# A change to a kernel

A Trainium2 kernel in Tile for eight cores. Each change is traced through the code before it is run; then its result is given, and at the end why.

## The inputs

From the reference program:

~~~python
D_MODEL = 1024
BATCH = 1
SEQ = 2048
DEPTH = 2
GRID_W = 64
CTX_LEN = 256
EPS = 1e-6
GDN_QK_HEADS = 8
GDN_V_HEADS = 16
GDN_HEAD_DIM = 128
GDN_QK_W = GDN_QK_HEADS * GDN_HEAD_DIM
GDN_V_W = GDN_V_HEADS * GDN_HEAD_DIM
GDN_QKV_W = 2 * GDN_QK_W + GDN_V_W
GDN_IN_W = GDN_QKV_W + GDN_V_W + 4 * GDN_V_HEADS
GDN_CHUNK = 64
LRU_W = D_MODEL
LRU_BLOCKS = 4
LRU_BS = LRU_W // LRU_BLOCKS
RG_C = 8.0
CONV_W = 4
CONV_LEFT = 2
N_GDN = (DEPTH + 1) // 2
N_LRU = DEPTH // 2
kernel_name = "hybrid_gdn_rglru_prefix_dit"
~~~

The reference program's inputs, by name, type and shape, before any split over the cores:

~~~text
x: bfloat16 [1, 2048, 1024]
c: bfloat16 [1, 1024]
ctx: bfloat16 [1, 256, 1024]
c_ctx: bfloat16 [1024]
mod_w: bfloat16 [2, 1024, 3072]
mod_b: bfloat16 [2, 3072]
norm_g: bfloat16 [2, 1024]
gdn_w_in: bfloat16 [1, 1024, 6208]
gdn_conv: bfloat16 [1, 4, 4096]
gdn_a_log: bfloat16 [1, 2, 16]
gdn_dt_bias: bfloat16 [1, 2, 16]
gdn_norm_g: bfloat16 [1, 128]
gdn_w_out: bfloat16 [1, 2048, 1024]
lru_w_in: bfloat16 [1, 1024, 2048]
lru_conv_w: bfloat16 [1, 4, 1024]
lru_conv_b: bfloat16 [1, 1024]
lru_w_r: bfloat16 [1, 2, 4, 256, 256]
lru_b_r: bfloat16 [1, 2, 1024]
lru_w_i: bfloat16 [1, 2, 4, 256, 256]
lru_b_i: bfloat16 [1, 2, 1024]
lru_lambda: bfloat16 [1, 2, 1024]
lru_w_out: bfloat16 [1, 1024, 1024]
final_g: bfloat16 [1024]
~~~

## The kernel

This version passes the check below. Parts that the changes do not touch are left out, as marked.

~~~python
import numpy as np
import ml_dtypes
import concourse.bass as bass
from concourse import mybir
BF = mybir.dt.bfloat16
F = mybir.dt.float32
ACT = mybir.ActivationFunctionType
OP = mybir.AluOpType
ALL = ("core_a", "core_b", "hbm")
RG = [list(range(8))]
EPS = 1e-6
NCH = 18
HALO = 259
OWN = 294
def input_shard_spec():
    return {"mod_w": (None, None, ALL), "mod_b": (None, ALL)}
NQB = 2
def _bwd_chunk(n):
    return 1 - n if n < 2 else 19 - n
def _rev(t, a, b):
    return t[:, b : (a - 1 if a else None) : -1]
def kernel(tc, ins, outs):
    nc = tc.nc
    PS = bass.MemoryType.PSUM
    bf = ml_dtypes.bfloat16
    out_dram = outs[0][0]
    pid = nc.sync.partition_id()
    r = np.arange(128)
    eye = np.eye(128)
    mneg = np.zeros((128, 4, 128))
    mneg[:, 0:2] = np.where(r[None, :] >= r[:, None], 0.0, -30000.0)[:, None]
    mneg[:, 2:4] = np.where(r[None, :] <= r[:, None], 0.0, -30000.0)[:, None]
    off = np.where((r[:, None] // 32) != (r[None, :] // 32), 1.0, 0.0)
    ndiag = -(1.0 - eye)
    esel3 = np.zeros((128, 36))
    esel2 = np.zeros((128, 36))
    for j in range(36):
        esel3[[j, 36 + j, 72 + j], j] = 1.0
        esel2[[j, 36 + j], j] = 1.0
    off16 = np.where(((r[:, None] // 32) == (r[None, :] // 32)) & ((r[:, None] // 16) != (r[None, :] // 16)), 1.0, 0.0)
    i16 = np.tile(np.eye(16).reshape(1, 256), (128, 1))
    cb = np.concatenate([eye, mneg.reshape(128, 512), off, ndiag, esel3, esel2, i16, off16], axis=1).astype(bf)
    cb_d = nc.inline_tensor(cb, name="cb")
    triF = (r[:, None] <= r[None, :]).astype(np.float32)
    triB = (r[:, None] >= r[None, :]).astype(np.float32)
    cf_d = nc.inline_tensor(np.concatenate([triF, triB], axis=1).astype(np.float32), name="cf")
    own = np.zeros((8, 34), dtype=np.float32)
    for p in range(8):
        own[p, 0] = 1.0 if p > 0 else 0.0
        own[p, 1] = 1.0 if p < 7 else 0.0
        own[p, 2 + 7 + p] = 1.0
        own[p, 18 + 7 + (7 - p)] = 1.0
    own_d = nc.inline_tensor(own, name="own")
    from contextlib import ExitStack
    es = ExitStack()
    cp = es.enter_context(tc.tile_pool(name="const", bufs=1))
    psA = es.enter_context(tc.tile_pool(name="psA", bufs=5, space=PS))
    psS = es.enter_context(tc.tile_pool(name="psS", bufs=3, space=PS))
    def PA(dt=F, n=512):
        return psA.tile([128, n], dt, name="pa", tag="pa")
    def PG():
        return psA.tile([128, 4, 128], F, name="pg", tag="pa")
    def PSq():
        return psS.tile([128, 4, 128], F, name="pq", tag="pq")
    cbt = cp.tile([128, cb.shape[1]], BF, name="cbt")
    IDN = cbt[:, 0:128]
    MNEG = cbt[:, 128:640].rearrange("p (a b) -> p a b", a=4)
    OFF = cbt[:, 640:768]
    NDIAG = cbt[:, 768:896]
    E3 = cbt[:, 896:932]
    E2 = cbt[:, 932:968]
    cft = cp.tile([128, 256], F, name="cft")
    TRIF, TRIB = cft[:, 0:128], cft[:, 128:256]
    I16 = cbt[:, 968:1224].rearrange("p (a b) -> p a b", a=16)
    OFF16 = cbt[:, 1224:1352]
    ones_f = cp.tile([128, 128], F, name="ones_f")
    nc.vector.memset(ones_f[:], 1.0)
    ones_b = cp.tile([128, 128], BF, name="ones_b")
    nc.vector.memset(ones_b[:], 1.0)
    epst = cp.tile([128, 1], F, name="epst")
    nc.vector.memset(epst[:], EPS)
    onec = cp.tile([128, 1], F, name="onec")
    nc.vector.memset(onec[:], 1.0)
    eps_on = cp.tile([128, 1], F, name="eps_on")
    nc.vector.memset(eps_on[:], 512.0 * EPS * 4.0 * EPS)
    powc = cp.tile([128, 18], F, name="powc")
    nc.gpsimd.memset(powc[:], -0.5)
    powh = cp.tile([128, 18], F, name="powh")
    nc.gpsimd.memset(powh[:], 0.5)
    P0 = cp.tile([128, 128], BF, name="P0")
    P1 = cp.tile([128, 128], BF, name="P1")
    P2 = cp.tile([128, 128], BF, name="P2")
    nc.vector.memset(P0[:], 0.0)
    nc.gpsimd.memset(P1[0:32, :], 0.0)
    nc.gpsimd.memset(P2[:], 0.0)
    def rows(src):
        return src.rearrange("a (b p) -> (a b) p", p=128)
    nc.scalar.dma_start(out=P0[0:8, :], in_=rows(ins["c"][:]))
# ... lines 99 to 102 left out
    Pm = cp.tile([128, 256], F, name="Pm")
    Pc = cp.tile([128, 128], F, name="Pc")
# ... lines 105 to 107 left out
    kk_p = es.enter_context(tc.tile_pool(name="kk", bufs=1))
    o_acc = kk_p.tile([128, NCH, 2, 128], BF, name="o_acc", tag="kA")
    zs = kk_p.tile([128, 2, NCH * 128], BF, name="zs", tag="kB")
    qT = kk_p.tile([128, NCH, 128], BF, name="qT", tag="kC")
    xT = kk_p.tile([128, 8, OWN], BF, name="xT")
    g4 = kk_p.tile([128, NCH, 4], F, name="g4")
    lw = es.enter_context(tc.tile_pool(name="lw", bufs=1))
    es1 = ExitStack()
    gp = es1.enter_context(tc.tile_pool(name="gdn", bufs=1))
    kvt = gp.tile([128, NCH, 3, 128], BF, name="kvt")
    ktok = kvt[:, :, 0, :]
    vtok = kvt[:, :, 1:3, :]
    kkf = gp.tile([128, NCH, 128], BF, name="kkf")
    kk16 = gp.tile([128, NCH, 128], BF, name="kk16")
    kko = gp.tile([128, NCH, 128], BF, name="kko")
    kqs = gp.tile([128, NCH, 128], BF, name="kqs")
    rk2 = gp.tile([128, NCH], F, name="rk2")
    qbd = []
    for i in range(NQB):
        t = gp.tile([128, 16, 2, 128], BF, name=f"qbd{i}")
        nc.gpsimd.memset(t[:], 0.0)
        qbd.append(t)
    Sst = [gp.tile([128, 4, 128], BF, name=f"S{i}") for i in range(2)]
    nc.vector.memset(Sst[0][:], 0.0)
    gcT3 = gp.tile([128, 2, 128], BF, name="gcT3")
    nsT3 = gp.tile([128, 2, 128], BF, name="nsT3")
    egT = gp.tile([128, 128], BF, name="egT")
    neg_eg = gp.tile([128, NCH, 4], F, name="neg_eg")
    kds = gp.tile([128, NCH, 4], F, name="kds")
    glx = gp.tile([128, NCH, 4], F, name="glx")
    es2 = ExitStack()
    wp = es2.enter_context(tc.tile_pool(name="win", bufs=1, side="right"))
    Wg = lw.tile([128, 8, 768], BF, name="Wg", tag="Wg")
    Wab = wp.tile([128, 8, 64], BF, name="Wab")
    irk = wp.tile([128, NCH], F, name="irk")
    Wsel = wp.tile([128, 8, 4, 2], BF, name="Wsel")
    win = ins["gdn_w_in"][0].rearrange("(k p) c -> p k c", p=128)
    hT = lw.tile([128, 8, NCH * 128], BF, name="hT", tag="big")
    diag0 = wp.tile([128, 4, 4, 128], BF, name="diag0")
    es3 = ExitStack()
    xp = es3.enter_context(tc.tile_pool(name="xp", bufs=3))
    xl = ins["x"][0].rearrange("(n p) d -> p n d", p=128)
    xts = {}
    def load_x(c0, nb):
        xt = xp.tile([128, 4, 1024], BF, name="xt", tag="xt")
        src = ins["ctx"][0].rearrange("(n p) d -> p n d", p=128) if c0 == 0 else xl[:, c0 - 2 : c0 - 2 + nb]
        nc.sync.dma_start(out=xt[:, 0:nb], in_=src)
        xts[c0] = xt
    modws = []
    for l in range(2):
        modw = xp.tile([128, 8, 384], BF, name=f"modw{l}", bufs=1)
# ... lines 159 to 162 left out
    sct = cp.tile([128, 16], F, name="sct")
    nc.scalar.activation(sct[:], Pc[:, 0:16], ACT.Tanh, scale=0.5)
    sc2 = cp.tile([128, 16], F, name="sc2")
    nc.vector.scalar_tensor_tensor(sc2[:], sct[:], 1.0, Pc[:, 0:16], OP.add, OP.mult)
    scb = cp.tile([128, 8, 2], BF, name="scb")
# ... lines 168 to 176 left out
    mymod = cp.tile([128, 3, 2, 2], F, name="mymod")
    mb = Pc[:, 16:22].rearrange("p (l t) -> p t l", l=2).unsqueeze(3).broadcast_to([128, 3, 2, 2])
    mmi = nc.vector.tensor_tensor(mymod[:], pmod[:, 0:12].rearrange("p (t l v) -> p t l v", t=3, l=2), mb, OP.add)
    modall = cp.tile([128, 8, 12], F, name="modall")
    mymod_f = mymod[:].rearrange("p t l v -> p (t l v)")
    with tc.collective(replica_groups=RG, shared_outs=[modall[:]], sems=1) as cc:
        (recv,) = cc.sems
        inc = cc.remote_dma_broadcast_einops(modall[:], mymod_f, remote_sem=recv, repeat="R p f -> S p R f")
        cc.wait_inc(recv, inc, acquire=[modall[:]])
    with tc.issue_after(mmi.ins):
        nc.vector.memset(Wg[:, :, 0:1], 0.0)
# ... lines 188 to 206 left out
    owt = cp.tile([128, 34], F, name="owt")
    nc.sync.dma_start(out=owt[:], in_=own_d[bass.ds(pid, 1), :].broadcast_to([128, 34]))
    dtb = cp.tile([128, 4], BF, name="dtb")
    alg = cp.tile([128, 4], BF, name="alg")
# ... lines 211 to 213 left out
    MOD = modall[:].rearrange("p R (t q) -> p (R t) q", t=3)
    Gm = cp.tile([128, 8, 4], F, name="Gm")
# ... lines 216 to 218 left out
    def SHIFT(l, v, m):
        return MOD[:, m, 2 * l + v : 2 * l + v + 1]
    def SCALE(l, v, m):
        return Gm[:, m, 2 * l + v : 2 * l + v + 1]
    def GATE(l, v, m):
        return MOD[:, 16 + m, 2 * l + v : 2 * l + v + 1]
    def param_T(i, P):
        pt = PA(BF, 1024)
        nc.tensor.transpose(pt[:, 0:128], P[:], IDN)
        nc.vector.tensor_copy(Pm[:, i * 128 : i * 128 + 128], pt[:, 0:128])
    ssq = wp.tile([128, NCH], F, name="ssq")
    rst = wp.tile([128, NCH], F, name="rst")
    jp = es3.enter_context(tc.tile_pool(name="junk", bufs=1))
    rp = es2.enter_context(tc.tile_pool(name="raw", bufs=2, side="right"))
    def hblk(blk):
# ... lines 234 to 238 left out
        for c in blk:
            if c % 2 == 0:
                jk = jp.tile([128, 1024], BF, name="jk")
                nc.scalar.activation(jk[:], xt[:, c - c0], ACT.Square, accum_out=ssq[:, c : c + 1])
            else:
                jk = jp.tile([128, 1024], BF, name="jk2")
# ... lines 245 to 263 left out
    def inproj(chunks, early=False):
        def PI(dt=F, n=512):
            if early:
                return psS.tile([128, n], dt, name="pi", tag="pq")
            return PA(dt, n)
# ... lines 269 to 273 left out
        raw = rp.tile([128, 4, 387], BF, name="raw")
# ... lines 275 to 285 left out
        vT = rp.tile([128, 2, 384], BF, name="vT")
        kT = rp.tile([128, 3, 128], BF, name="kT")
        for m in (1, 2, 3, 0):
# ... lines 289 to 291 left out
            th = rp.tile([128, 384], BF, name="th")
# ... lines 293 to 301 left out
        for i, c in enumerate(chunks):
# ... lines 303 to 306 left out
            jk = rp.tile([128, 128], BF, name="jks")
            sk = rp.tile([128, 1], F, name="sk")
# ... lines 309 to 323 left out
    def zproj(chunks):
        c0, n = chunks[0], len(chunks) * 128
        t0 = c0 * 128
        for m in range(2):
            ps = PA()
            for k in range(8):
                nc.tensor.matmul(ps[:, 0:n], lhsT=Wg[:, k, 512 + m * 128 : 640 + m * 128], rhs=hT[:, k, t0 : t0 + n], start=(k == 0), stop=(k == 7))
            th = rp.tile([128, 384], BF, name="th")
            tanhs.append(nc.scalar.activation(th[:, 0:n], ps[:, 0:n], ACT.Tanh, scale=0.5))
            nc.vector.scalar_tensor_tensor(zs[:, m, t0 : t0 + n], th[:, 0:n], 1.0, ps[:, 0:n], OP.add, OP.mult)
            nc.vector.tensor_scalar(zs[:, m, t0 : t0 + n], zs[:, m, t0 : t0 + n], ngh[:], None, OP.mult)
            yield
    Ds = {}
    GN = ((0, 2), (2, 4), (6, 4), (10, 4), (14, 4))
# ... lines 338 to 342 left out
    def d_free(g):
        return g < 3 or (GN[g - 3][0] + GN[g - 3][1] - 1) in s0_done
    def both(a, b):
        la = lb = True
        while la or lb:
            la = la and next(a, "end") != "end"
            lb = lb and next(b, "end") != "end"
            yield
    def dpart(g):
# ... lines 352 to 354 left out
        D = dp.tile([128, 4, 4, 128], BF, name="D", bufs=3)
# ... lines 356 to 366 left out
    def vpart(g):
        n0, G = GN[g]
        D = Ds[g]
        vdf = dp.tile([128, 4, G, 32], BF, name="vdf", tag="vdf")
        vdb = dp.tile([128, 2, G, 32], BF, name="vdb", tag="vdb")
# ... lines 372 to 379 left out
        A = 4 * G
        scr1 = nc.dram_tensor(f"scr1_{g}", [A, 4, 32, 32], BF)
        scr2 = nc.dram_tensor(f"scr2_{g}", [8, A, 2, 16, 16], BF)
# ... lines 383 to 385 left out
        NB = 8 * A
        xin = dp.tile([128, 16, 16], BF, name="xin")
# ... lines 388 to 392 left out
    def back(g, eng):
        xin, scr2 = xins[g]
        NB = 32 * GN[g][1]
        X = dp.tile([128, 16, 16], F, name="X")
        tmp = dp.tile([128, 16, 16], F, name="tmp")
# ... lines 398 to 404 left out
        xo = dp.tile([128, 2, 16, 16], BF, name="xo")
        hb = NB // 2
        XT = X[:].rearrange("p a b -> p b a")
# ... lines 408 to 414 left out
    def group_a(g, eng):
        yield from dpart(g)
        yield from vpart(g)
        yield from back(g, eng)
    def idle(k):
        for _ in range(k):
            yield
    def until(f):
        while not f():
            yield
    v_done = set()
    def mark(g):
        v_done.add(g)
        yield
    def back2(g):
        yield from back(g, nc.gpsimd)
    def group_b(g):
        A = 4 * GN[g][1]
        qb = qbd[g % NQB]
        for i in range(8):
            q = slice(16 * i, 16 * i + 16)
            nc.sync.dma_start(out=qb[q, 0:A].rearrange("p a m c -> p (a m) c")[:, :, q], in_=scrs[g][i].rearrange("a m r c -> r (a m) c"))
    def pair(t, n):
        a, b = n, _bwd_chunk(n)
        st = b - a
        e = b + (1 if st > 0 else -1)
        return t[:, a : (e if e >= 0 else None) : st]
    def step(g, n):
        n0, G = GN[g]
        i = n - n0
        D = Ds[g]
# ... lines 446 to 451 left out
        def d4(t):
            return t.rearrange("p (d h) c -> p d h c", d=2)
        def b4(t):
            return pair(t, n).unsqueeze(2).broadcast_to([128, 2, 2, 128])
        Ot = sq.tile([128, 4, 128], BF, name="Ot")
        Vo = sq.tile([128, 4, 128], BF, name="Vo")
        Pt = sq.tile([128, 4, 128], BF, name="Pt", bufs=3)
# ... lines 459 to 465 left out
        zt = sq.tile([128, 4, 128], BF, name="zt")
        nc.scalar.copy(zt[:], pz[:])
        Ke = sq.tile([128, 4, 128], BF, name="Ke")
# ... lines 469 to 475 left out
        QT = sq.tile([128, 4, 128], BF, name="QT")
# ... lines 477 to 483 left out
        Qd = sq.tile([128, 4, 128], BF, name="Qd")
        nc.vector.tensor_tensor(Qd[:], pz3[:], Q16, OP.add)
        kds2 = sq.tile([128, 4], F, name="kds2")
        nc.vector.tensor_tensor(kds2[:].rearrange("p (d h) -> p d h", d=2), kds[:, n].rearrange("p (d h) -> p d h", d=2), pair(rk2, n).unsqueeze(2).broadcast_to([128, 2, 2]), OP.mult)
        Kd = sq.tile([128, 4, 128], BF, name="Kd", bufs=3)
        nc.gpsimd.tensor_tensor(d4(Kd[:]), b4(ktok), kds2[:].rearrange("p (d h) -> p d h", d=2).unsqueeze(3).broadcast_to([128, 2, 2, 128]), OP.mult)
        yield
        ebc = sq.tile([128, 4, 128], BF, name="ebc")
        nc.sync.dma_start(out=ebc[:].rearrange("p s t -> p (s t)"), in_=eg_d[n : n + 1].rearrange("n s t -> n (s t)").broadcast_to([128, 512]))
        py = PG()
        for s in range(4):
            nc.tensor.matmul(py[:, s, :], lhsT=Vo[:, s], rhs=QT[:, s, :], start=(s == 0), stop=True, skip_group_check=True)
        yt = sq.tile([128, 4, 128], BF, name="yt")
# ... lines 497 to 499 left out
        for it in range(3):
            pq = PG()
            Qn = sq.tile([128, 4, 128], BF, name="Qn", tag="Qn", bufs=4)
# ... lines 503 to 516 left out
        wT = sq.tile([128, 4, 128], BF, name="wT")
        nc.scalar.copy(wT[:], pw[:])
        qd = sq.tile([128, 4, 128], BF, name="qd")
# ... lines 520 to 527 left out
        ysb = sq.tile([128, 4, 128], BF, name="ysb")
        nc.scalar.copy(ysb[:], pv[:])
        yield
        pS = PSq()
# ... lines 532 to 540 left out
        yield
        second = (n == 1) or (n >= 10)
        if second:
            nc.vector.tensor_tensor(pair(o_acc, n), d4(po[:]), pair(o_acc, n), OP.add)
        else:
            nc.scalar.copy(pair(o_acc, n), d4(po[:]))
        yield
    zall = ([0, 1], [2, 3, 4], [5, 6, 7], [8, 9, 10], [11, 12, 13], [14, 15], [16, 17])
    def onorm(ca, cb2):
        sel = slice(ca, cb2 + 1, cb2 - ca)
        oq = fp.tile([128, 2, 2, 128], BF, name="oq")
        nc.vector.tensor_tensor(oq[:], o_acc[:, sel], o_acc[:, sel], OP.mult)
        q2 = fp.tile([128, 2, 128], BF, name="q2")
        nc.scalar.activation(q2[:], qT[:, sel, :], ACT.Square, scale=0.256)
        yield
        pn = PG()
        nc.tensor.matmul(pn[:], lhsT=ones_b[:], rhs=oq[:].rearrange("p a h t -> p (a h) t"), start=True, stop=False, skip_group_check=True)
        for c in range(2):
            nc.tensor.matmul(pn[:, 2 * c : 2 * c + 2], lhsT=ones_b[:], rhs=q2[:, c : c + 1, :].broadcast_to([128, 2, 128]), start=False, stop=True, skip_group_check=True)
        rs = fp.tile([128, 2, 2, 128], F, name="rs")
        rsf = rs[:].rearrange("p a h t -> p (a h) t")
        with tc.issue_after(pre6.ins):
            nc.scalar.activation(rsf, pn[:], ACT.Ln, bias=eps_on[:], scale=1.0 / 128)
        rsb = fp.tile([128, 2, 2, 128], BF, name="rsb")
        nc.scalar.activation(rsb[:], rs[:], ACT.Exp, scale=-0.5)
        yield
        fo = rsb
        nc.vector.tensor_tensor(fo[:], o_acc[:, sel], rsb[:], OP.mult)
        yield
        for a, c in enumerate((ca, cb2)):
            for h in range(2):
                zc = zs[:, h, c * 128 : c * 128 + 128]
                if c < 2:
                    dst = sendb[:, 4 * c : 4 * c + 4, h, HALO + 2 : HALO + 34]
                    nc.gpsimd.tensor_tensor(dst, fo[:, a, h].rearrange("p (S t) -> p S t", S=4), zc.rearrange("p (S t) -> p S t", S=4), OP.mult)
                else:
                    r0 = 2 * (c - 2)
                    dst = sendb[:, :, h, 2:258].rearrange("p S (c r) -> p S c r", r=32)[:, :, :, r0 : r0 + 2]
                    eng = nc.gpsimd if (h == 0 and a == 0) else nc.vector
                    eng.tensor_tensor(dst, fo[:, a, h].rearrange("p (r S c) -> p S c r", r=2, S=8), zc.rearrange("p (r S c) -> p S c r", r=2, S=8), OP.mult)
    def run(g):
        for _ in g:
            pass
    def mix(a, b, ra=1, rb=1):
        live = [True, True]
        while any(live):
            for q, (g, r_) in enumerate(((a, ra), (b, rb))):
                for _ in range(r_):
                    if live[q] and next(g, "end") == "end":
                        live[q] = False
    def chain(*gs):
        for g in gs:
            yield from g
    pab = PA()
    pab_first = [True]
    def gate_mm(blk):
        for c in blk:
            for k in range(8):
                nc.tensor.matmul(pab[:, c * 8 : c * 8 + 8], lhsT=hT[:, k, c * 128 : c * 128 + 128], rhs=Wsel[:, k].rearrange("p g c -> p (g c)"), start=pab_first[0], stop=(k == 7), skip_group_check=True)
                pab_first[0] = False
    run(hblk([0, 1]))
    run(hblk([2, 3, 4, 5]))
    param_T(1, P2)
    ngh = cp.tile([128, 1], F, name="ngh")
    nc.vector.tensor_scalar(ngh[:], Pm[:, 144:145], 0.5, None, OP.mult)
    for m in range(4):
        for j in range(4):
            c0 = 128 + m * 4 + j
            nc.vector.tensor_scalar(diag0[:, m, j, :], IDN, Pm[:, c0 : c0 + 1], None, OP.mult)
    run(hblk([14, 15, 16, 17]))
    pidv = nc.vector.partition_id()
    nc.vector.tensor_copy(Wsel[:], Wab[:].rearrange("p k (g c) -> p k g c", g=4)[:, :, :, bass.ds(pidv * 2, 2)])
# ... lines 613 to 617 left out
    param_T(0, P1)
    with tc.issue_after(tanh_i[-1].ins):
        preg = nc.scalar.preload_act_table_set("natural_log_exp_and_others")
    gt = es3.enter_context(tc.tile_pool(name="gates", bufs=1))
    bias8 = gt.tile([128, 2, 2, 2], F, name="bias8")
    nc.vector.memset(bias8[:], 0.0)
    nc.vector.tensor_copy(bias8[:, :, 0, :], dtb[:].rearrange("p (d h) -> p d h", d=2))
    coef8 = gt.tile([128, 2, 2, 2], F, name="coef8")
    nc.vector.memset(coef8[:], -1.0)
    with tc.issue_after(preg.ins):
        nc.scalar.activation(coef8[:, :, 0, :], alg[:].rearrange("p (d h) -> p d h", d=2), ACT.Exp)
    nc.vector.tensor_scalar(coef8[:, :, 0, :], coef8[:, :, 0, :], -1.0, None, OP.mult)
    sgn8 = gt.tile([128, 2, 2, 2], F, name="sgn8")
    nc.vector.memset(sgn8[:], 1.0)
    nc.vector.memset(sgn8[:, :, 1, :], -1.0)
    def f8(t):
        return t[:].rearrange("p a b c -> p (a b c)").unsqueeze(1).broadcast_to([128, NCH, 8])
    zz = gt.tile([128, NCH, 8], F, name="zz")
    nc.vector.tensor_tensor(zz[:], pab[:, 0 : NCH * 8].rearrange("p (c e) -> p c e", e=8), f8(sgn8), OP.mult)
    nc.vector.tensor_tensor(zz[:], zz[:], f8(bias8), OP.add)
    az = gt.tile([128, NCH, 8], F, name="az")
    nc.vector.scalar_tensor_tensor(az[:], zz[:], -1.0, zz[:], OP.mult, OP.min)
    ez = gt.tile([128, NCH, 8], F, name="ez")
    with tc.issue_after(preg.ins):
        nc.scalar.activation(ez[:], az[:], ACT.Exp)
    lamn = gt.tile([128, 16], F, name="lamn")
    LAM = Pm[:, 104:120]
# ... lines 645 to 647 left out
    lz = gt.tile([128, NCH, 8], F, name="lz")
    nc.scalar.activation(lz[:], ez[:], ACT.Ln, bias=onec[:])
    sp4 = cp.tile([128, 16], F, name="sp4")
    nc.scalar.activation(sp4[:], lamn[:], ACT.Ln, bias=onec[:])
    lmx = gt.tile([128, 16], F, name="lmx")
    nc.vector.tensor_scalar(lmx[:], LAM, -1.0, 0.0, OP.mult, OP.max)
    nc.vector.tensor_tensor(sp4[:], sp4[:], lmx[:], OP.add)
    nsp4 = cp.tile([128, 16], F, name="nsp4")
# ... lines 656 to 659 left out
    lbs = gt.tile([128, NCH, 4], F, name="lbs")
    for kd, dst in ((0, g4), (1, lbs)):
        src = lz[:].rearrange("p c (d k h) -> p c d k h", d=2, k=2)
# ... lines 663 to 669 left out
    gcs = gt.tile([128, NCH * 4], F, name="gcs")
    nc.vector.tensor_copy(gcs[:], pcs[:, 0:72])
    gtot = gt.tile([128, NCH * 4], F, name="gtot")
    nc.vector.tensor_copy(gtot[:], pcs[:, 72:144])
    lbf = lbs[:].rearrange("p n s -> p (n s)")
    nsv = gt.tile([128, NCH * 4], F, name="nsv")
    nc.vector.tensor_tensor(nsv[:], lbf, gcs[:], OP.subtract)
    kdt = gt.tile([128, NCH * 4], F, name="kdt")
    nc.vector.tensor_tensor(kdt[:], nsv[:], gtot[:], OP.add)
    egt = gt.tile([128, NCH * 4], F, name="egt")
    nc.scalar.activation(egt[:], gcs[:], ACT.Exp)
    nc.scalar.activation(kds[:].rearrange("p n s -> p (n s)"), kdt[:], ACT.Exp)
    nc.scalar.activation(glx[:].rearrange("p n s -> p (n s)"), gtot[:], ACT.Exp)
    nc.vector.tensor_scalar(neg_eg[:].rearrange("p n s -> p (n s)"), egt[:], -1.0, None, OP.mult)
    def split_T(srcf, parts, dstT):
        st = gt.tile([128, 2, parts, 36], BF, name="spl", tag="spl", bufs=2)
        cur = srcf
        for i in range(parts):
            s3 = cur.rearrange("p (u c) -> p u c", u=2)
            nc.vector.tensor_copy(st[:, :, i, :], s3)
            if i + 1 < parts:
                nx = gt.tile([128, NCH * 4], F, name="nx", tag="nx", bufs=2)
                nc.vector.tensor_tensor(nx[:].rearrange("p (u c) -> p u c", u=2), s3, st[:, :, i, :], OP.subtract)
                cur = nx[:]
        K = parts * 36
        for u in range(2):
            pt = PA(BF, 1024)
            nc.tensor.transpose(pt[0:K, 0:128], st[:, u].rearrange("p a b -> p (a b)"), IDN)
            nc.vector.tensor_copy(dstT[0:K, u, :], pt[0:K, 0:128])
    split_T(gcs[:], 3, gcT3)
    split_T(nsv[:], 3, nsT3)
    egb = gt.tile([128, NCH * 4], BF, name="egb")
    nc.vector.tensor_copy(egb[:], egt[:])
    pte = PA(BF, 1024)
    nc.tensor.transpose(pte[0:72, 0:128], egb[:], IDN)
    nc.vector.tensor_copy(egT[0:72, :], pte[0:72, 0:128])
    eg_d = nc.dram_tensor("eg_d", [NCH, 4, 128], BF)
    nc.sync.dma_start(out=eg_d[:].rearrange("n s t -> (n s) t"), in_=egT[0:72, :])
    es3.close()
    dp = es1.enter_context(tc.tile_pool(name="dp", bufs=2, reuse_waits="tile"))
    sq = es1.enter_context(tc.tile_pool(name="seq", bufs=2, reuse_waits="tile"))
    mix(group_a(0, nc.gpsimd), inproj([16, 17], True), 1, 2)
    run(inproj([4, 5], True))
    run(inproj([14, 15], True))
    run(dpart(1))
    run(vpart(1))
    with tc.issue_after(xin_dma[1].ins):
        group_b(0)
    mix(inproj([6, 7], True), chain(idle(4), back(1, nc.gpsimd)))
    group_b(1)
    mix(inproj([12, 13], True), dpart(2), 2, 1)
    ip_done = []
    def tail():
        yield from inproj([8, 9])
        yield from inproj([10, 11])
        ip_done.append(1)
        fillers.append(chain(vpart(2), dpart(3), vpart(3), idle(2), back2(2), back2(3), until(lambda: 4 in v_done), back2(4)))
        fillers.append(chain(idle(8), dpart(4), vpart(4), idle(6), mark(4)))
        for blk in zall:
            yield from zproj(blk)
    def ctx_halo():
        for h in range(2):
            nc.vector.tensor_copy(sendb[:, 1:8, h, HALO : HALO + 2], sendb[:, 0:7, h, HALO + 32 : HALO + 34])
            nc.gpsimd.tensor_copy(sendb[:, 0:7, h, HALO + 34 : HALO + 35], sendb[:, 1:8, h, HALO + 2 : HALO + 3])
        yield
    def xtrans():
        for m in range(8):
            pt = PA(BF, 1024)
            sl = slice(m * 128, m * 128 + 128)
            nc.tensor.transpose(pt[:, 0:128], xo_t[:, 0, sl], IDN)
            nc.tensor.transpose(pt[:, 128:256], xo_t[:, 1, sl], IDN)
            nc.tensor.transpose(pt[:, 256:294], xo_t[0:38, 2, sl], IDN[0:38, 0:38])
            nc.any.tensor_copy(xT[:, m, 2:258], pt[:, 0:256])
            nc.any.tensor_copy(xT[:, m, 0:2], pt[:, 256:258])
            nc.any.tensor_copy(xT[:, m, 258:294], pt[:, 258:294])
            yield
    def wload():
# ... lines 747 to 749 left out
        for k in range(4):
            nc.gpsimd.dma_start(out=Wo0[:, 4 * k : 4 * k + 4], in_=wo0_d[:, 4 * k : 4 * k + 4])
            yield
        xcr = ins["x"][0].rearrange("(r c) d -> c r d", c=64)
        for c in range(8):
            nc.sync.dma_start(out=xo_t[32 * (c % 4) : 32 * (c % 4) + 32, c // 4, :], in_=xcr[bass.ds(pid * 8 + c, 1), :, :].rearrange("a r d -> (a r) d"))
            if c % 2 == 1:
                yield
        nc.sync.dma_start(out=xo_t[0:2, 2, :], in_=xcr[bass.ds((pid * 8 + 63) % 64, 1), 30:32, :].rearrange("a r d -> (a r) d"))
        nc.sync.dma_start(out=xo_t[2:3, 2, :], in_=xcr[bass.ds((pid * 8 + 8) % 64, 1), 0:1, :].rearrange("a r d -> (a r) d"))
        cx = ins["ctx"][0]
        nc.sync.dma_start(out=xo_t[3:5, 2, :], in_=cx[bass.ds((pid * 32 + 254) % 256, 2), :])
        nc.sync.dma_start(out=xo_t[5:37, 2, :], in_=cx[bass.ds(pid * 32, 32), :])
        nc.sync.dma_start(out=xo_t[37:38, 2, :], in_=cx[bass.ds((pid * 32 + 32) % 256, 1), :])
        for _ in range(6):
            yield
        yield from xtrans()
    grp = {n: g for g, (n0, G) in enumerate(GN) for n in range(n0, n0 + G)}
    live = []
    tick = 0
    nstep = 0
    z = tail()
    zdone = False
    norms = []
    b_want = []
    b_done = {0, 1}
    fillers = []
    while nstep < 18 or live or norms or fillers:
        if nstep < 18 and tick % 4 == 0 and grp[nstep] in b_done:
            live.append([nstep, step(grp[nstep], nstep), 0])
            nstep += 1
        for L in list(live):
            n = L[0]
            if next(L[1], "end") == "end":
                live.remove(L)
                if n >= 10:
                    norms.append(onorm(_bwd_chunk(n), n))
                continue
            L[2] += 1
            if L[2] == 1:
                s0_done.add(n)
            if L[2] == 3 and n == 1:
                b_want.append(2)
            if L[2] == 3 and n in (5, 9):
                b_want.append(grp[n] + 2)
        while b_want and b_want[0] in a_fin:
            b_done.add(b_want[0])
            group_b(b_want.pop(0))
        for _ in range(0 if zdone else (4 if not ip_done else tick % 2)):
            if next(z, "end") == "end":
                zdone = True
                es2.close()
                Wo0 = lw.tile([128, 16, 1024], BF, name="Wo0", tag="big")
                es4 = ExitStack()
                op = es4.enter_context(tc.tile_pool(name="own", bufs=1, reuse_waits="tile"))
                xo_t = lw.tile([128, 3, 1024], BF, name="xo_t", tag="Wg")
                sendb = op.tile([128, 8, 2, OWN], BF, name="sendb")
                for h in range(2):
                    nc.gpsimd.memset(sendb[:, 0:1, h, 0:2], 0.0)
                    nc.gpsimd.memset(sendb[:, 7:8, h, 258:259], 0.0)
                    nc.gpsimd.memset(sendb[:, 0:1, h, HALO : HALO + 2], 0.0)
                    nc.gpsimd.memset(sendb[:, 7:8, h, HALO + 34 : HALO + 35], 0.0)
                fp = es4.enter_context(tc.tile_pool(name="fin", bufs=2, reuse_waits="tile"))
                with tc.issue_after(tanhs[-1].ins):
                    pre6 = nc.scalar.preload_act_table_set("natural_log_exp_and_others")
                fillers.append(chain(onorm(0, 1), ctx_halo()))
                fillers.append(wload())
                break
        for q in (fillers, norms):
            for g in list(q[:3]):
                if next(g, "end") == "end":
                    q.remove(g)
        tick += 1
    for h in range(2):
        lasth = nc.vector.tensor_copy(sendb[:, 1:8, h, 0:2], sendb[:, 0:7, h, 256:258])
        nc.scalar.copy(sendb[:, 0:7, h, 258:259], sendb[:, 1:8, h, 2:3])
    rcv = lw.tile([128, 8, 2 * OWN], BF, name="rcv", tag="Wg")
    sb3 = sendb[:].rearrange("p S h t -> p S (h t)")
    with tc.collective(replica_groups=RG, shared_outs=[rcv[:]], sems=1) as cc:
        (recv,) = cc.sems
        inc = cc.remote_dma_broadcast_einops(rcv[:], sb3, remote_sem=recv, rearrange="R p S f -> S p R f")
        trig = [q for q in nc.cur_bb.bb.instructions if "Remote" in type(q).__name__ or "Remote" in str(getattr(q, "opcode", ""))][-1]
        cc.wait_inc(recv, inc, acquire=[rcv[:]])
    es4.close()
    es1.close()
    lw2 = es.enter_context(tc.tile_pool(name="lw2", bufs=1, reuse_waits="tile"))
    Wi1 = lw2.tile([128, 8, 2048], BF, name="Wi1", tag="Wi1")
    wi1_d = ins["lru_w_in"][0].rearrange("(k p) c -> p k c", p=128)
    Wri = lw2.tile([128, 2, 2, 4, 2, 256], BF, name="Wri")
    Wo1 = lw2.tile([128, 8, 1024], BF, name="Wo1")
    gbc = lw2.tile([128, 1024], BF, name="gbc")
    with tc.issue_after(trig):
        for h in range(2):
            nc.gpsimd.dma_start(out=Wi1[:, :, 1024 * h : 1024 * h + 1024], in_=wi1_d[:, :, 1024 * h : 1024 * h + 1024])
# ... lines 844 to 849 left out
    diag1 = lw2.tile([128, 8, 4, 128], BF, name="diag1")
    for m in range(8):
        for j in range(4):
            nc.vector.tensor_scalar(diag1[:, m, j, :], IDN, Pm[:, 32 + j * 8 + m : 33 + j * 8 + m], None, OP.mult)
    hp = es.enter_context(tc.tile_pool(name="hp", bufs=1, reuse_waits="tile"))
    f1 = es.enter_context(tc.tile_pool(name="f1", bufs=2, reuse_waits="tile"))
    x1T = kk_p.tile([128, 8, OWN], F, name="x1T", tag="kA")
    x1q = hp.tile([128, 8, OWN], BF, name="x1q", tag="u4")
    for m in range(8):
        ps = PA()
        for k in range(16):
            nc.tensor.matmul(ps[:, 0:OWN], lhsT=Wo0[:, k, m * 128 : m * 128 + 128], rhs=rcv[:, k // 2, (k % 2) * OWN : (k % 2) * OWN + OWN], start=(k == 0), stop=(k == 15))
        nc.vector.scalar_tensor_tensor(x1T[:, m, 0:HALO], ps[:, 0:HALO], GATE(0, 0, m), xT[:, m, 0:HALO], OP.mult, OP.add)
        nc.vector.scalar_tensor_tensor(x1T[:, m, HALO:OWN], ps[:, HALO:OWN], GATE(0, 1, m), xT[:, m, HALO:OWN], OP.mult, OP.add)
        nc.scalar.activation(x1q[:, m], x1T[:, m], ACT.Square)
    pn = PG()
    pnf = pn[:].rearrange("p a b -> p (a b)")
    for m in range(8):
        nc.tensor.matmul(pnf[:, 0:OWN], lhsT=ones_b[:], rhs=x1q[:, m], start=(m == 0), stop=(m == 7))
    rs1 = hp.tile([128, OWN], F, name="rs1")
    nc.scalar.activation(rs1[:], pnf[:, 0:OWN], ACT.Ln, bias=epst[:], scale=1.0 / 1024)
    nc.scalar.activation(rs1[:], rs1[:], ACT.Exp, scale=-0.5)
    h1 = hp.tile([128, 8, OWN], BF, name="h1")
    for m in range(8):
        nc.vector.tensor_tensor(h1[:, m], x1T[:, m], rs1[:], OP.mult)
        nc.scalar.activation(h1[:, m, 0:HALO], h1[:, m, 0:HALO], ACT.Identity, bias=SHIFT(1, 0, m), scale=SCALE(1, 0, m))
        nc.vector.tensor_scalar(h1[:, m, HALO:OWN], h1[:, m, HALO:OWN], SCALE(1, 1, m), SHIFT(1, 1, m), OP.mult, OP.add)
    xb = hp.tile([128, 8, OWN], BF, name="xb")
    xc = kk_p.tile([128, 8, 288], BF, name="xc", tag="kC")
    hbr = cp.tile([128, 32], F, name="hbr")
    nc.vector.tensor_scalar(hbr[:], Pm[:, 72:104], 0.5, None, OP.mult)
    gp2 = es.enter_context(tc.tile_pool(name="gp2", bufs=2, reuse_waits="tile"))
    avbv = lw.tile([128, 2, 2, 8, 288], F, name="avbv", tag="big")
# ... lines 883 to 885 left out
    thi = kk_p.tile([128, 2, 8, 288], BF, name="thi", tag="kB")
    rsum = cp.tile([128, 2, 2, 8], F, name="rsum")
    def xpart(nblk):
        mp = slice(2 * nblk, 2 * nblk + 2)
        for m in (2 * nblk, 2 * nblk + 1):
            ps = PA()
            for k in range(8):
                nc.tensor.matmul(ps[:, 0:OWN], lhsT=Wi1[:, k, m * 128 : m * 128 + 128], rhs=h1[:, k], start=(k == 0), stop=(k == 7))
            nc.vector.tensor_copy(xb[:, m], ps[:, 0:OWN])
        for sl in (slice(0, 2), slice(HALO, HALO + 2)):
            nc.vector.tensor_scalar(xb[:, mp, sl], xb[:, mp, sl], owt[:, 0:1], None, OP.mult)
        for sl in (slice(258, 259), slice(OWN - 1, OWN)):
            nc.vector.tensor_scalar(xb[:, mp, sl], xb[:, mp, sl], owt[:, 1:2], None, OP.mult)
        for m in (2 * nblk, 2 * nblk + 1):
            ps = PSq().rearrange("p a b -> p (a b)")
            for j in range(4):
                nc.tensor.matmul(ps[:, 0:256], lhsT=diag1[:, m, j, :], rhs=xb[:, m, j : j + 256], start=(j == 0), stop=False, skip_group_check=True)
                nc.tensor.matmul(ps[:, 256:288], lhsT=diag1[:, m, j, :], rhs=xb[:, m, HALO + j : HALO + j + 32], start=False, stop=(j == 3), skip_group_check=True)
            nc.vector.tensor_scalar(xc[:, m], ps[:, 0:288], Pm[:, 64 + m : 65 + m], None, OP.add)
    lasts = []
    def gpart(nblk):
        for m in (2 * nblk, 2 * nblk + 1):
            mo = m % 2
            for d in range(2):
                e = d * 8 + m
                for gate in range(2):
                    ps = PA()
                    for k in range(2):
                        nc.tensor.matmul(ps[:, 0:288], lhsT=Wri[:, gate, d, nblk, k, mo * 128 : mo * 128 + 128], rhs=xc[:, 2 * nblk + k], start=(k == 0), stop=(k == 1))
                    bb = hbr[:, gate * 16 + e : gate * 16 + e + 1]
                    if gate == 0:
                        thr = gp2.tile([128, 288], F, name="thr", bufs=3)
                        nc.scalar.activation(thr[:], ps[:, 0:288], ACT.Tanh, bias=bb, scale=0.5, accum_out=rsum[:, d, 1, m : m + 1])
                        nc.vector.tensor_reduce(rsum[:, d, 0, m : m + 1], thr[:, 256:288], mybir.AxisListType.X, OP.add)
                        nc.scalar.activation(av[:, d, m], thr[:], ACT.Exp, bias=nsp4[:, e : e + 1], scale=nsp4[:, e : e + 1])
# ... lines 921 to 923 left out
                a2 = gp2.tile([128, 288], F, name="a2")
# ... lines 925 to 927 left out
    gz = hp.tile([128, 8, 256], BF, name="gz", tag="u3")
    def zpart(m):
        ps = PSq().rearrange("p a b -> p (a b)")
        for k in range(8):
            nc.tensor.matmul(ps[:, 0:256], lhsT=Wi1[:, k, 1024 + m * 128 : 1152 + m * 128], rhs=h1[:, k, 2:258], start=(k == 0), stop=(k == 7))
        th = f1.tile([128, 256], F, name="th1")
        lasts.append(nc.scalar.activation(th[:], ps[:, 0:256], ACT.Tanh, scale=0.5))
        nc.vector.tensor_scalar(th[:], th[:], 0.25, 0.25, OP.mult, OP.add)
        nc.vector.tensor_tensor(gz[:, m], th[:], ps[:, 0:256], OP.mult)
# ... lines 937 to 947 left out
    summ = hp.tile([128, 2, 2, 8, 2], F, name="summ")
    for seg in range(2):
        nc.vector.tensor_tensor(rsum[:, :, seg], rsum[:, :, seg], nsp4[:].rearrange("p (d m) -> p d m", d=2), OP.mult)
    with tc.issue_after(lasts[-1].ins):
        lastx = nc.scalar.activation(summ[:, :, :, :, 0], rsum[:], ACT.Exp)
    hv = lw2.tile([128, 2, 8, 288], F, name="hv", tag="Wi1")
    for q in range(4):
        mq = slice(2 * q, 2 * q + 2)
        with tc.issue_after(lastx.ins):
            nc.scalar.activation(bv[:, :, mq], bv[:, :, mq], ACT.Sqrt)
        for m in range(2 * q, 2 * q + 2):
            for d in range(2):
                (nc.vector if d == 0 else nc.gpsimd).tensor_tensor(bv[:, d, m], thi[:, d, m], bv[:, d, m], OP.mult)
                for seg, (s0, s1) in enumerate(((256, 288), (0, 256))):
                    sl = slice(s0, s1) if d == 0 else slice(s1 - 1, (s0 - 1) if s0 else None, -1)
                    nc.vector.tensor_tensor_scan(hv[:, d, m, sl], av[:, d, m, sl], bv[:, d, m, sl], 0.0, OP.mult, OP.add)
    for d in range(2):
        for seg, (s0, s1) in enumerate(((256, 288), (0, 256))):
            e = s1 - 1 if d == 0 else s0
            nc.vector.tensor_copy(summ[:, d, seg, :, 1], hv[:, d, :, e])
    sall = hp.tile([128, 8, 64], F, name="sall")
    sf = summ[:].rearrange("p d s m a -> p (d s m a)")
    with tc.collective(replica_groups=RG, shared_outs=[sall[:]], sems=1) as cc:
        (recv,) = cc.sems
        inc = cc.remote_dma_broadcast_einops(sall[:], sf, remote_sem=recv, repeat="R p f -> S p R f")
        cc.wait_inc(recv, inc, acquire=[sall[:]])
    sv = sall[:].rearrange("p R (d s m a) -> p d a m s R", d=2, s=2, m=8)
    hin = hp.tile([128, 2, 8], F, name="hin")
    for d in range(2):
        Aq = gp2.tile([128, 8, 2, 8], F, name="Aq")
        Hq = gp2.tile([128, 8, 2, 8], F, name="Hq")
        for s in range(2):
            rs_ = slice(None) if d == 0 else slice(None, None, -1)
            nc.vector.tensor_copy(Aq[:, :, s, :], sv[:, d, 0, :, s, rs_])
            nc.vector.tensor_copy(Hq[:, :, s, :], sv[:, d, 1, :, s, rs_])
        nc.vector.memset(Aq[:, :, 0, 0:1], 0.0)
        st = gp2.tile([128, 8, 16], F, name="st")
        nc.vector.tensor_tensor_scan(st[:].rearrange("p m s -> p (m s)"), Aq[:].rearrange("p m s R -> p (m s R)"), Hq[:].rearrange("p m s R -> p (m s R)"), 0.0, OP.mult, OP.add)
        oh = owt[:, 2 + 16 * d : 18 + 16 * d].unsqueeze(1).broadcast_to([128, 8, 16])
        nc.vector.tensor_tensor(st[:], st[:], oh, OP.mult)
        nc.vector.tensor_reduce(hin[:, d, :], st[:], mybir.AxisListType.X, OP.add)
    for d in range(2):
        e = 0 if d == 0 else 255
        t1 = gp2.tile([128, 8], F, name="t1")
        nc.vector.tensor_tensor(t1[:], av[:, d, :, e], hin[:, d, :], OP.mult)
        nc.vector.tensor_tensor(bv[:, d, :, e], bv[:, d, :, e], t1[:], OP.add)
    yv = hp.tile([128, 8, 256], BF, name="yv")
    for m in range(8):
# ... lines 996 to 998 left out
        nc.gpsimd.tensor_tensor(yv[:, m], hv[:, 0, m, 0:256], gz[:, m], OP.mult)
    ov = out_dram.rearrange("(r R t c) d -> t c r R d", R=8, t=2, c=4)
    fallb = lw.tile([128, 2, 8, 1024], BF, name="fallb", tag="big")
    pos = [PA() for _ in range(4)]
    for k in range(8):
        for m in range(8):
            nc.tensor.matmul(pos[m // 2][:, (m % 2) * 256 : (m % 2) * 256 + 256], lhsT=Wo1[:, k, m * 128 : m * 128 + 128], rhs=yv[:, k], start=(k == 0 and m % 2 == 0), stop=(k == 7), skip_group_check=True)
    for t in range(2):
        x2b = hp.tile([128, 8, 128], BF, name=f"x2b{t}")
        x2q = hp.tile([128, 8, 128], BF, name=f"x2q{t}")
        for m in range(8):
            o0 = (m % 2) * 256 + t * 128
            nc.vector.scalar_tensor_tensor(x2b[:, m], pos[m // 2][:, o0 : o0 + 128], GATE(1, 0, m), x1T[:, m, 2 + t * 128 : 130 + t * 128], OP.mult, OP.add)
            if m % 4 == 3:
                nc.scalar.activation(x2q[:, m - 3 : m + 1], x2b[:, m - 3 : m + 1], ACT.Square)
# ... lines 1014 to 1016 left out
        rs2 = hp.tile([128, 1], F, name=f"rs2{t}")
        nc.vector.tensor_scalar(rs2[:], pn[:, 0, 0:1], 1.0 / 1024, EPS, OP.mult, OP.add)
        nc.gpsimd.tensor_tensor(rs2[:], rs2[:], powc[:, 0:1], OP.pow)
        pt = psS.tile([128, 1024], BF, name="ptf", tag="pq")
        for m in range(8):
            nc.tensor.transpose(pt[:, m * 128 : m * 128 + 128], x2b[:, m], IDN)
        fin = hp.tile([128, 1024], BF, name=f"fin{t}")
        nc.vector.scalar_tensor_tensor(fin[:], pt[:], rs2[:], gbc[:], OP.mult, OP.mult)
        fall = fallb[:, t]
        with tc.collective(replica_groups=RG, shared_outs=[fall], sems=1) as cc:
            (recv,) = cc.sems
            inc = cc.remote_dma_broadcast_einops(fall, fin[:], remote_sem=recv, repeat="R p f -> S p R f")
            cc.wait_inc(recv, inc, acquire=[fall])
        for c in range(4):
            (nc.sync if c % 2 == 0 else nc.scalar).dma_start(out=ov[t, c], in_=fall[32 * c : 32 * c + 32])
    es.close()
~~~

## The check

Each version is built for the chip and then run in the instruction-level simulator with its race detector on. The run must end, and the outputs must be finite and agree with the reference within bounds. A version can fail by a data race, a semaphore race, a deadlock, NaN or inf, wrong values, a read of memory that it has not written, or a refusal by the build. The simulator fills memory that was never written with NaN and refuses most reads of bytes that still belong to an earlier tile. Tile gives a tile its slot at its first write; tiles of one tag take their slots in the order in which the code first writes them, while other ready work may be reordered; a deadlock over slots is found when the kernel is built.

## Change 1, to the kernel above

~~~diff
--- before.py
+++ after.py
@@ -1,6 +1,7 @@
 import numpy as np
 import ml_dtypes
 import concourse.bass as bass
+from concourse.replica_groups import get_cc_xor_peer_info
 from concourse import mybir
 BF = mybir.dt.bfloat16
 F = mybir.dt.float32
@@ -1003,6 +1004,7 @@
     for k in range(8):
         for m in range(8):
             nc.tensor.matmul(pos[m // 2][:, (m % 2) * 256 : (m % 2) * 256 + 256], lhsT=Wo1[:, k, m * 128 : m * 128 + 128], rhs=yv[:, k], start=(k == 0 and m % 2 == 0), stop=(k == 7), skip_group_check=True)
+    fins = []
     for t in range(2):
         x2b = hp.tile([128, 8, 128], BF, name=f"x2b{t}")
         x2q = hp.tile([128, 8, 128], BF, name=f"x2q{t}")
@@ -1022,11 +1024,20 @@
             nc.tensor.transpose(pt[:, m * 128 : m * 128 + 128], x2b[:, m], IDN)
         fin = hp.tile([128, 1024], BF, name=f"fin{t}")
         nc.vector.scalar_tensor_tensor(fin[:], pt[:], rs2[:], gbc[:], OP.mult, OP.mult)
-        fall = fallb[:, t]
-        with tc.collective(replica_groups=RG, shared_outs=[fall], sems=1) as cc:
-            (recv,) = cc.sems
-            inc = cc.remote_dma_broadcast_einops(fall, fin[:], remote_sem=recv, repeat="R p f -> S p R f")
-            cc.wait_inc(recv, inc, acquire=[fall])
+        fins.append(fin)
+    with tc.collective(replica_groups=RG, shared_outs=[fallb[:]], sems=2) as cc:
+        for arm in tc.SwitchCoreId([mybir.EngineType.Pool]):
+            rank = arm.logical % 8
+            peer = [get_cc_xor_peer_info(arm.logical - rank + r_, r_, node_id_4=arm.node_id_4) for r_ in range(8)]
+            if not rank:
+                cc.wait_entry_barrier(synchronizes=[fallb[:, :, 1:8]])
+            for t in range(2):
+                if rank:
+                    cc.remote_dma(fallb[:, t, rank, :], fins[t][:], remote_sem=cc.sems[t], pid=peer[rank].peer_pid, routing_id=peer[rank].peer_routing_id, dma_engine_mask=peer[rank].peer_dma_mask)
+                else:
+                    cc.wait_inc(cc.sems[t], sum(bin(p.peer_dma_mask).count("1") for p in peer[1:]), acquire=[fallb[:, t, 1:8]])
+    for t in range(2):
+        nc.vector.tensor_copy(fallb[:, t, 0, :], fins[t][:])
         for c in range(4):
-            (nc.sync if c % 2 == 0 else nc.scalar).dma_start(out=ov[t, c], in_=fall[32 * c : 32 * c + 32])
+            (nc.sync if c % 2 == 0 else nc.scalar).dma_start(out=ov[t, c], in_=fallb[32 * c : 32 * c + 32, t])
     es.close()
~~~

### Trace

1. The diff, in order.
   - The import brings in `get_cc_xor_peer_info`, a host-side helper.
   - `fins = []` is a Python list. The loop over `t` now ends at `fins.append(fin)`, and the two collectives inside it go.
   - One collective over `fallb[:]` with `sems=2` replaces them. It holds a switch on the core id for the Pool engine, an entry barrier and waits for rank 0, and two remote DMAs for each of ranks 1 to 7.
   - A second loop over `t` copies `fins[t]` into `fallb[:, t, 0, :]` on VectorE and issues four output DMAs that read `fallb[32 * c : 32 * c + 32, t]`.
   - No PSUM bank, pool or tag is added. `fallb` keeps tag "big".

2. Do both `fin` tiles outlive their loop trip? They are named `f"fin{t}"` in `hp`, a pool with `bufs=1`, so fin0 and fin1 are two tags with one slot each. The same holds for `x2b{t}`, `x2q{t}` and `rs2{t}`. Holding both handles until the collective displaces nothing, because both tags already existed. `ptf` rotates in `psS`, and its last reader is the `scalar_tensor_tensor` into `fin`, which stays in the loop. This closes.

3. Shapes. `fallb` is [128, 2, 8, 1024] BF. `fallb[:, t, rank, :]` is [128, 1024], equal to `fins[t][:]`. The copy target `fallb[:, t, 0, :]` is [128, 1024]. The output source `fallb[0:32, t]` is [32, 8, 1024], and for c=3 it is `fallb[96:128, t]`. Those are the shapes that `fall[32 * c : 32 * c + 32]` had. `ov[t, c]` is c, R, d with sizes 32, 8, 1024. The new copy is BF to BF in SBUF on VectorE, which is legal. Nothing is out of bounds.

4. Which core does each sender address? The list takes `get_cc_xor_peer_info(arm.logical - rank + r_, r_, ...)`, so for entry r_ the source is base + r_ and the xor mask is r_.
   - With a base that is a multiple of 8, r_=1 leads from base+1 to base+0, r_=4 from base+4 to base, and r_=7 from base+7 to base.
   - A sender of rank 5 uses `peer[5]`, so its destination is rank 0 and its block is `fallb[:, t, 5, :]`.
   - The entry for r_=0 is computed but never used to send or count.
   
   Blocks 1 to 7 arrive in disjoint places, and only on rank 0.

5. Can the counts on rank 0 be met too early or never? For t=0 the wait is on `cc.sems[0]`, and for t=1 on `cc.sems[1]`. Each amount is the sum of the bits of `peer_dma_mask` over seven senders. Each sender sends once per `t`, with the same mask in `dma_engine_mask`. The Trainium skill says that a semaphore shared by transfers in flight shows landed data only at the full count. Here one wait asks for the full total of the seven transfers, and each `t` has its own semaphore, so a transfer of t=1 cannot fill the count for t=0. If a transfer adds one per engine of its mask, the totals agree. The expression that computes the wait matches the one that is sent, and no mismatch is printed.

6. Is the receive buffer on rank 0 free when peers write? `fallb` takes the slot of `avbv`, whose last use is in the yv stage. Rank 0 calls `cc.wait_entry_barrier(synchronizes=[fallb[:, :, 1:8]])`. Senders make no explicit call before `cc.remote_dma`. Whether that call itself holds the sender until the entry signals is behaviour of the builder, and the Trainium skill does not say. No race or deadlock is established by the printed lines.

7. Rank 0's own block: `nc.vector.tensor_copy(fallb[:, t, 0, :], fins[t][:])` is written before the four DMAs of that `t`. Tile orders a read after the writes it overlaps, and the acquire covers `fallb[:, t, 1:8]`. For t=0 the output then reads block 0 from the copy and blocks 1 to 7 from the peers. For t=1 the same holds. Rank 0 has the full result.

8. What do the other seven cores read? The removed lines were a broadcast:
   `inc = cc.remote_dma_broadcast_einops(fall, fin[:], remote_sem=recv, repeat="R p f -> S p R f")`.
   It filled all eight blocks on every core, and every core waited with `cc.wait_inc(recv, inc, acquire=[fall])`. In the new code a core of rank 3 runs the `if rank:` arm for t=0 and t=1, which writes into rank 0's memory. It has no wait and receives nothing. Then it runs the loop common to all cores: the copy writes block 0, and the DMAs read `fallb[0:32, t]`, that is all of blocks 0 to 7.
   - Bytes written on rank 3 per partition and `t`: 1024 elements x 2 B = 2048.
   - Bytes read per partition and `t`: 8 x 2048 = 16384.
   - Unwritten: 14336 per `t`, or 28672 over both.

9. Is there any other writer of those bytes under the name `fallb`? The name is created after the recurrence, at `fallb = lw.tile(... tag="big")`. Its uses are the collective, the copy and the output DMAs. No memset covers blocks 1 to 7. The slot of "big" has had hT (8 x 2304 x 2 = 36864 B), Wo0 (32768 B) and avbv (2 x 2 x 8 x 288 x 4 = 36864 B). `fallb` takes 2 x 8 x 1024 x 2 = 32768 B of it. On ranks 1 to 7 the 28672 unfilled bytes therefore hold what avbv left. These are float32 words that the DMA would carry out as bf16.

10. Is the output DMA limited to rank 0? `(nc.sync if c % 2 == 0 else nc.scalar).dma_start(out=ov[t, c], ...)` stands outside the switch, with no condition on the core. It is issued on all eight cores, so the read of step 8 happens on seven cores on any schedule. The question whether only rank 0's output is compared would spare the values, but not the read itself. The one doubt is whether `shared_outs=[fallb[:]]` makes the simulator count the whole buffer as written on cores where no peer writes.

11. Weighing. The shapes, destinations, slots and semaphore totals hold up. The sender's entry order rests on an unseen call and is only possible trouble. The certain fault is on ranks 1 to 7: the output DMAs read blocks 1 to 7 of `fallb`, which nothing writes there and whose bytes belonged to `avbv`. The check refuses such a read when it meets it. If it were let through, the outputs of those cores would be wrong or not finite, unless rank 0 alone is judged. The forecast is a refused read of memory that the tile never had written.

Verdict before the run: it reads memory that it has not written, or goes out of bounds (chance of passing: 33 in 100).

### Result

The version read memory that it had not written, or went out of bounds.

~~~text
concourse.bass_interp.WorkerFailure: Worker process crashed during simulation: 2 (exit code 1), 3 (exit code 1), 7 (exit code 1), 8 (exit code 1)
Worker 2 raised RuntimeError: Attempt to read data for sbuf tensor fallb_5587 (id: 671) accessed memory that's potentially conflicting with
- avbv_4916 (line 883, id: 614)
(The other workers' errors are in this exception's `raised`, and on stderr.)
~~~

## Why change 1 failed

Another version passed the same check. Against the failing version (the hunks that bear on the fault; 9 others are left out):

~~~diff
--- before.py
+++ after.py
@@ -1038,6 +1067,8 @@
                     cc.wait_inc(cc.sems[t], sum(bin(p.peer_dma_mask).count("1") for p in peer[1:]), acquire=[fallb[:, t, 1:8]])
     for t in range(2):
         nc.vector.tensor_copy(fallb[:, t, 0, :], fins[t][:])
-        for c in range(4):
-            (nc.sync if c % 2 == 0 else nc.scalar).dma_start(out=ov[t, c], in_=fallb[32 * c : 32 * c + 32, t])
+    with tc.If(pid == 0):
+        for t in range(2):
+            for c in range(4):
+                nc.sync.dma_start(out=ov[t, c], in_=fallb[32 * c : 32 * c + 32, t])
     es.close()
~~~

The removed `remote_dma_broadcast_einops(fall, fin[:], ..., repeat="R p f -> S p R f")` filled all eight blocks of `fallb` on every core. In the new switch, an arm with nonzero `rank` only pushes `fins[t]` towards rank 0, so blocks 1 to 7 arrive on rank 0 alone.

The copy after the join writes `fallb[:, t, 0, :]`, and four unconditional output DMAs per `t` read `fallb[32 * c : 32 * c + 32, t]`, all eight blocks. The sender arms announce no count. The join pads them up to rank 0's total, so nothing hangs there, but padding brings no bytes. On ranks 1 to 7, 7 x 2048 = 14336 bytes per partition and `t` still belong to `avbv`, the earlier "big" tile. The message names that pair for worker 2; for workers 3, 7 and 8 the same cause is likely.

The rule, that most reads of an earlier tile's bytes are refused, comes from the check and the message. `with tc.If(pid == 0):` cures it: the other cores no longer issue the read.

A chip has no such refusal and would store stale float32 bytes as bf16 on seven cores (not run). Whether that spoils the result depends on whose output is used, which the printed lines do not say.

The trace in hindsight. Step 8 decided it, with steps 9 and 10 closing the other writers and the missing condition. One detail is false: step 3 labels the first axis of `ov[t, c]` as c. It is r, of size 32, since c has size 4 and is already indexed; the sizes given are right. Step 8's "no wait" holds of the sender's arm only, and there only in the sense of no `cc.wait_inc`: the reads of `fallb` after the join wait for the padded count. The byte counts hold: 16384 bytes read, 2048 written, 14336 left per `t`, 28672 over both.

Step 6 placed the last use of `avbv` in the yv stage, which rests on left-out lines. Step 4's xor destinations rest on the helper and step 5's one count per engine on the send call, neither of which is printed.

The result settles step 10's doubt: `shared_outs=[fallb[:]]` does not make the buffer count as written. The printed hunk shows rank 0's `cc.wait_inc` line unchanged, but the switch, the barrier and the sends of the passing version are not printed, so its pass does not by itself confirm steps 4 to 6. Its outputs are stored by core 0 alone.

To carry over. When a broadcast to all cores becomes a gather to one, check every later read of the receive buffer on the cores that now only send, and whether that read stands under a condition on the core.
